# A change to a kernel

A Trainium2 kernel in raw Bass. Each change is traced through the code before it is run; then its result is given, and at the end why.

## The inputs

From the reference program:

~~~python
D_MODEL = 1024
BATCH = 1
SEQ = 256
DEPTH = 2
D_FF = 2816
NORM_EPS = 1e-6
LRU_WIDTH = 512
LRU_HEADS = 8
LRU_HEAD_DIM = LRU_WIDTH // LRU_HEADS
LRU_CONV_WIDTH = 4
LRU_C = 8.0
MLA_HEADS = 8
QK_NOPE_DIM = 64
QK_ROPE_DIM = 32
V_HEAD_DIM = 64
Q_LORA_RANK = 384
KV_LORA_RANK = 256
ROPE_THETA = 10000.0
Q_BLOCK = 128
CONV_CH = 512
CONV_WIDTH = 31
N_BRANCH = 3
IN_A = 2 * LRU_WIDTH
IN_B = Q_LORA_RANK + KV_LORA_RANK + QK_ROPE_DIM
IN_C = 2 * CONV_CH
IN_G = N_BRANCH * D_MODEL
D_IN = IN_A + IN_B + IN_C + IN_G
MAX_POS_OFFSET = 4096
N_HEADS = 16
HEAD_DIM = 64
ATTN_WIDTH = N_HEADS * HEAD_DIM
DILATED_PATTERNS = ((128, 1), (512, 4), (2048, 16))
N_GROUPS = len(DILATED_PATTERNS)
FOX_Q_BLOCK = 128
ROT_DIM = HEAD_DIM // 4
ROPE_THETA_2 = 500000.0
D_FF_2 = -(-8 * D_MODEL // (3 * 256)) * 256
RMS_EPS = 1e-6
NEG_INF = -1e30
N_MIXERS = 2
N_A_LAYERS = (DEPTH + 1) // 2
N_B_LAYERS = DEPTH // 2
_drawn_inputs = setup_inputs
def setup_inputs(seed=0):
    out = dict(first_inputs(seed))
    for name, value in second_inputs(seed + 1).items():
        if name != "x":
            out[name + "_2"] = value
    return out
def setup_inputs(seed=0):
    import zlib
    import numpy as np
    out = dict(_drawn_inputs(seed))
    spreads = {}
    factors = {'ffn1_norm': 3.658,
     'mix_norm': 2.968,
     'lru_b_gate': 8.0,
     'q_norm': 8.0,
     'kv_norm': 8.0,
     'conv_ln_g': 3.847,
     'conv_ln_b': 3.898,
     'ffn2_norm': 4.258,
     'a_norm_2': 6.989,
     'b_norm_2': 6.551,
     'ffn_norm_2': 2.667,
     'final_norm_2': 2.667}
    for name, (base, spread) in spreads.items():
        noise = np.random.default_rng([zlib.crc32(name.encode()), seed]).standard_normal(out[name].shape)
        drawn = base * np.exp(spread * noise) if base else spread * noise
        out[name] = __import__('jax').numpy.asarray(drawn.astype(out[name].dtype))
    for name, factor in factors.items():
        out[name] = (out[name] * factor).astype(out[name].dtype)
    return out
~~~

## The kernel

This version passes the check below. Parts that the changes do not touch are left out, as marked.

~~~python
from contextlib import ExitStack
import numpy as np
import concourse.bass as bass
from concourse import mybir
F32, F32R, BF16, I32 = mybir.dt.float32, mybir.dt.float32r, mybir.dt.bfloat16, mybir.dt.int32
ACT, ALU = mybir.ActivationFunctionType, mybir.AluOpType
AX = mybir.AxisListType.X
P = 128
S, D, DEPTH = 256, 1024, 2
RB = S // P
KT = D // P
FF = 2816
# ... lines 13 to 20 left out
EPS = 1e-6
NEG = -1e30
TWO_PI = 2.0 * np.pi
NORM_TURNS = [(f"norm{b}", "split") for b in range(4)]
# ... lines 25 to 84 left out
COUNTS = {
    "ffn": {"slot": 3 * UNITS, **turn_counts(FFN_TURNS), "x": 4, "norm": 1, "ffn": 1, "gain": 1},
    "mix": {**unit_counts(MIX_UNITS), **turn_counts(MIX_TURNS), "x": 4, "norm": 1, "mix": 1, "gain": 1},
    "fin": {"x": 4, "norm": 1},
    "dil": {**unit_counts(DIL_UNITS), **turn_counts(DIL_TURNS), "x": 4, "norm": 1, "head": NH, "gain": 1},
    "fox": {**unit_counts(FOX_UNITS), **turn_counts(FOX_TURNS), "x": 4, "norm": 1, "head": NH, "gain": 1},
}
KEYS = ("slot", "turn", "thi", "tdve", "tact", "x", "norm", "gain", "ffn", "unit", "udve", "uact", "mix", "head")
LAYER = ("ffn", "mix", "ffn")
TAIL = ("dil", "ffn", "fox", "ffn", "fin")
class Base:
    def __init__(self, at, layer, first, final, ffn_scale):
# ... lines 97 to 102 left out
        self.x, self.norm, self.gain, self.ffn, self.mix, self.head = (at[k] for k in ("x", "norm", "gain", "ffn", "mix", "head"))
# ... lines 104 to 112 left out
    for (before, b), (p, after) in zip(phases, phases[1:]):
        after.by_residue = p == "dil"
# ... lines 115 to 134 left out
def program(nc, w_stream, gains, vecs, gate_w, chunks, b_f, fins, consts, x_in, positions, out):
    ctx = ExitStack()
    with ctx:
        def sb(name, shape, dt=F32):
            return ctx.enter_context(nc.sbuf_tensor(name, shape, dt))
        def sem(name):
            return ctx.enter_context(nc.semaphore(name))
# ... lines 142 to 147 left out
        x = sb("x", [P, RB, D])
# ... lines 149 to 156 left out
        small = sb("small", [P, 256])
        arena = sb("arena", [P, 22600])
        psum = ctx.enter_context(nc.psum_tensor("psum", [P, 8, W], F32))
        def con_(n):
            return con[:, CON[n][0]:CON[n][0] + CON[n][1]]
        def vec_(n, i=0, m=1):
            return vec[:, VEC[n][0] + i:VEC[n][0] + i + m]
        ident = con_("ident")
        at = [0]
        def sm(n):
            at[0] += n
            return small[:, at[0] - n:at[0]]
        ss, rs, rs8, ss4, rs4 = sm(2), sm(2), sm(2), sm(4), sm(4)
        mhalf, lsc, lexp, lt = sm(8), sm(4), sm(4), sm(20)
        negmax, den, rden = sm(32), sm(32), sm(32)
        posf, bf_bc = sm(2), sm(NH)
        rs_res, rs_f, ss8, ss_f = sm(2), sm(2), sm(8), sm(4)
        posi = sb("posi", [P, RB], I32)
        mcos, msin = sb("mcos", [P, RB, ROPE // 2]), sb("msin", [P, RB, ROPE // 2])
        ang = sb("ang", [P, 4, RB * ROPE // 2])
        def region(start, *shape):
            n = int(np.prod(shape))
            a = arena[:, start:start + n]
            if len(shape) == 2:
                a = a.rearrange("p (a b) -> p a b", b=shape[1])
            if len(shape) == 3:
                a = a.rearrange("p (a b c) -> p a b c", b=shape[1], c=shape[2])
            return a
        o_merged, o_g, o_stage, o_pb = 0, 2048, 4096, 6144
        o_lru = o_pb + RB * (QR + KVR + ROPE)
        o_conv = o_lru + 4 * (S + LTAPS - 1) + 4 * 4 * S
        o_mla = o_conv + 4 * (S + TAPS - 1) + 4 * S + 2 * S
        merged, g_row, stage = region(o_merged, RB, D), region(o_g, 4, RB, W), region(o_stage, 2, RB, W)
        pb = region(o_pb, RB, QR + KVR + ROPE)
        q_row, k_row = region(o_merged, RB, MH, QK), region(o_stage, RB, MH, QK)
        xpad, xa = region(o_lru, 4, S + LTAPS - 1), region(o_lru + 1036, 4, S)
        gr, gi, gel = (region(o_lru + 1036 + n * 1024, 4, S) for n in (1, 2, 3))
        ltmp = region(o_lru, 4, S)
        bias_g = region(o_lru, RB, W)
        cpad, cacc = region(o_conv, 4, S + TAPS - 1), region(o_conv + 1144, 4, S)
        csq = region(o_conv, 4, S)
        crs = region(o_conv + 1144 + 1024, 2, S)
        ctap = region(o_conv + 1144 + 1024, 2, S)
        qT, kT = region(o_mla, MH, S), region(o_mla + 2048, MH, S)
        v_row = region(o_mla + 4096, RB, LRU)
        pm = [[region(o_mla + 5120 + 384 * b + 128 * rb, (rb + 1) * P) for rb in range(RB)] for b in range(2)]
        ptm = [region(at_, 3 * P) for at_ in (o_mla + 5888, o_mla + 6272)]
        gw = region(o_mla + 5120, 4, 2, P)
        o_junk = o_mla + 6272
        junk = arena[:, o_junk:o_junk + D]
        f_sg, f_h = region(o_mla, RB, 256), region(o_mla + 512, RB, 256)
        gfin = arena[:, o_g:o_g + D]
        d_stage = region(0, 2, RB, W)
        d_T = [region(2048 + 1536 * n, 6, S) for n in range(3)]
        d_v = [region(6656 + 768 * n, RB, GROUPS * P) for n in range(3)]
        d_p = [region(8960 + W * n, W) for n in range(2)]
        d_pt = [region(9984 + W * n, W) for n in range(2)]
        d_rot = [region(13056 + 128 * n, P) for n in range(4)]
        d_x = region(16384, RB, D)
        x_q, x_k = region(0, RB, NH, HD + 2), region(2112, RB, NH, HD + 2)
        x_v = region(4224, RB, D)
        x_qT, x_kT = region(6272, NH, S), region(10368, NH, S)
        x_p = [[region(14464 + 384 * b + 128 * rb, (rb + 1) * P) for rb in range(RB)] for b in range(2)]
        x_pt = [region(at_, 3 * P) for at_ in (15232, 17856)]
        x_o = region(15616, RB, D)
        x_lf = region(17664, 6, RB * NH)
        rscr = [region(o_junk + 256 * n, RB, MH, 16) for n in range(4)]
        loaded = [sem(f"loaded{r}") for r in range(3)]
        hi_done, lo_done, slot_used = sem("hi_done"), sem("lo_done"), sem("slot_used")
        turned, thi, tdve, tact = sem("turned"), sem("turn_hi"), sem("turn_dve"), sem("turn_act")
        x_done, ss_done, r_done = sem("x_done"), sem("ss_done"), sem("r_done")
        silu_done, h_row, ffn_out = sem("silu_done"), sem("h_row_done"), sem("ffn_out_in_psum")
        udve, uact = sem("unit_out_dve"), sem("unit_out_act")
        gain_in, vec_in, gw_in, fin_in = sem("gain_in"), sem("vec_in"), sem("gate_w_in"), sem("final_gain_in")
        bias_in = [sem(f"bias_in{r}") for r in range(3)]
        bias_used = sem("bias_used")
        pos_in, con_in, rest_in = sem("positions_in"), sem("first_constants_in"), sem("other_constants_in")
        x_loaded = [sem(f"x_in{c}") for c in range(2)]
        piece_in, piece_hi, piece_lo = [sem(f"first_piece_in{n}") for n in range(4)], sem("first_piece_hi"), sem("first_piece_lo")
        out_act, out_dve = sem("out_quarter_act"), sem("out_quarter_dve")
        masks_done, trig_act, trig_pool = sem("masks_done"), sem("trig_act"), sem("trig_pool")
        s_in, max_done, exp_done, p_turned = sem("scores_in_psum"), sem("max_done"), sem("exp_done"), sem("p_turned")
# ... lines 239 to 244 stand in the diff
        lam_dve, lam_act = sem("lambda_dve"), sem("lambda_act")
        pads, xpad_in, xa_done, gates_in, gates_out = sem("pads"), sem("xpad_in"), sem("xa_done"), sem("gates_in_psum"), sem("gates_out")
        tanh_done, sqrt_done, ya_f, ya_hi, ya_lo = (sem(n) for n in ("tanh_done", "sqrt_done", "ya_row", "ya_hi", "ya_lo"))
        sig_out, conv_done, mean_in, cent_done, sq_done, var_in, vare_done, rstd_done, cnorm_done, csilu_done, yc_hi, yc_lo = (
            sem(n) for n in ("glu_sig", "conv_done", "mean_in_psum", "centred", "sq_done", "var_in_psum", "var_eps",
                             "rstd_done", "conv_normed", "conv_silu", "yc_hi", "yc_lo"))
        rope_q, rope_k, conv_pool = sem("rope_q"), sem("rope_k"), sem("conv_pool")
        ix_done, scan_done = sem("i_times_x"), sem("scan_done")
        g_row_in, g_sig = sem("gate_row"), sem("gate_sig")
        merged_done, merged_two, bias_merged = sem("merged_done"), sem("merged_two_branches"), sem("conv_bias_merged")
        uk_in = sem("uk_in_psum")
        mla_s, mla_max, mla_exp, mla_rden, mla_normed = (sem(n) for n in ("mla_scores", "mla_max", "mla_exp", "mla_rden", "mla_normed"))
        mla_turned, mla_pt, mla_pv, mla_hi, mla_lo = (sem(n) for n in ("mla_p_turned", "mla_pt_out", "mla_pv", "mla_out_hi", "mla_out_lo"))
        rot_done, fox_act, fox_dve, fox_pe, fox_ones = sem("rot_done"), sem("fox_act"), sem("fox_dve"), sem("fox_c_in_psum"), sem("fox_ones")
        stored, pool_waits = sem("stored"), sem("pool_waits")
        phases, _ = bases()
        block = ctx.enter_context(nc.Block())
        bank = lambda b: psum[:, b]
        pair = lambda u: psum[:, 2 * (u % 2):2 * (u % 2) + 2]
        tbank = lambda t: psum[:, 6 + t % 2]
        def run_phases(eng, phase):
            for p, b in phases:
                phase(p, b)
        def ring(b, i):
            return (b.ring + i) % 3
        def third(b, i):
            return b.third + (b.ring + i) // 3
        def product_in(eng, b, units, name):
            eng.wait_ge(slot_used, b.slot + units.slots_upto(name))
        def unit_products(eng, b, j):
            eng.wait_ge(slot_used, b.slot + (2 if isinstance(j, int) and j == 0 else j * 3 + 1))
        def gate_up(b, j):
            if isinstance(j, int) and j == 0:
                return pair(1 if b.final else 0)
            return psum[:, 4:6]
        def h_of(b, j, part):
            t0 = 2 if isinstance(j, int) and j == UNITS - 1 else 0
            return braT[:, part, t0:t0 + 2]
        def mla_scores(h, rb):
            return psum[:, 6 + h % 2, rb * P:rb * P + (rb + 1) * P]
        def conv_acc(t):
            return psum[:, 4 + t // 2, (t % 2) * S:(t % 2 + 1) * S]
        def lru_gate(t):
            return psum[:, 6 + t // 2, (t % 2) * S:(t % 2 + 1) * S]
        def place(groups, bank0, h, rb):
            n = groups * (rb + 1) * P
            if groups == 1:
                return psum[:, bank0 + h % 2, rb * P:rb * P + n]
            if rb == 0:
                return psum[:, {4: 4, 6: 5}[bank0], 0:n]
            first_bank = {4: 2, 6: 6}[bank0]
            return psum[:, first_bank:first_bank + 2].rearrange("p a b -> p (a b)")[:, 0:n]
        def item(b, groups, h, rb):
            return (b.head + h) * 2 + (2 if groups == 1 else rb + 1)
        def signal(ins, what, groups, rb):
            if groups > 1:
                ins.then_inc(what, 1)
            elif rb == RB - 1:
                ins.then_inc(what, 2)
        def scores(groups, h, rb):
            return place(groups, 4, h, rb)
        def turned_p(groups, h, rb):
            return place(groups, 6, h, rb)
        def buffers(groups):
            return 2 if groups == 1 else 1
        def output_lag(groups):
            return 4 if groups == 1 else 2
        def o_banks(groups, round_):
            return psum[:, 2 - 2 * (round_ % 2):4 - 2 * (round_ % 2)] if groups == 1 else psum[:, 0:2]
        def by_token(b, ap):
            return ap.rearrange("p (m c) -> p c m", c=4) if b.by_residue else ap
        def in_order(b, ap):
            return ap.rearrange("p (c m) -> p c m", c=4) if b.by_residue else ap
        def dil_tiles(u, group):
            pair_, t, g = dil_chunks(u)[group[0]]
            first = "qk".index(t) * GROUPS + g
            return d_T[pair_ % 3][:, first:first + len(group)], [dil_chunks(u)[n][1] for n in group]
        def dil_bank(i):
            return (6 if i >= 4 * PAIRS - 2 else 4) + i % 2
        def dil_out_of(first):
# ... lines 325 to 400 left out
        def _(act):
# ... lines 402 to 425 left out
            def squares(b):
                act.wait_ge(x_done, b.x + 4)
                for rb in range(RB):
                    act.activation(junk, x[:, rb], ACT.Square, accum_out=ss[:, rb:rb + 1]).then_inc(ss_done, 1)
                    act.drain()
            def half_squares(n, of, done=None):
                for rb in range(RB):
                    src = (x, d_x)[of][:, rb, n * W:(n + 1) * W]
                    ins = act.activation(junk[:, 0:W], src, ACT.Square, accum_out=ss8[:, 4 * n + 2 * of + rb:4 * n + 2 * of + rb + 1])
                    if done and rb == RB - 1:
                        ins.then_inc(done, 2)
                    act.drain()
# ... lines 438 to 471 left out
            def ffn(b):
# ... lines 473 to 483 left out
                def silu(j):
                    unit_products(act, b, j)
                    for rb in range(RB):
                        act.activation(f_sg[:, rb], gate_up(b, j)[:, rb, 0:256], ACT.Silu, scale=rs[:, rb:rb + 1]).then_inc(silu_done, 1)
# ... lines 488 to 499 left out
                act.wait_ge(r_done, b.norm + 1)
# ... lines 501 to 511 left out
                if b.next and b.next.by_residue:
                    act.wait_ge(x_done, b.next.x + 2)
                    half_squares(0, 0)
# ... lines 515 to 520 left out
            def mix(b):
# ... lines 522 to 534 left out
                act.wait_ge(r_done, b.norm + 1)
# ... lines 536 to 590 left out
                rows("glu", [stage[:, 0, rb] for rb in range(RB)], rs)
# ... lines 592 to 598 left out
                rows("val", [stage[:, 1, rb] for rb in range(RB)], rs)
                upto(5)
                rows("pa0", [stage[:, 0, rb] for rb in range(RB)], rs)
# ... lines 602 to 606 left out
                rows("pa1", [stage[:, 1, rb] for rb in range(RB)], rs)
# ... lines 608 to 623 left out
                        upto(12)
                act.wait_ge(lat_row, M + 1)
                for n, (c0, c1) in enumerate(((0, QR), (QR, QR + KVR))):
                    for rb in range(RB):
                        act.activation(junk[:, 0:c1 - c0], pb[:, rb, c0:c1], ACT.Square, accum_out=ss4[:, 2 * n + rb:2 * n + rb + 1])
                        act.drain()
                act.sem_inc(lat_ss, 1)
                upto(13)
                act.wait_ge(lat_r, M + 1)
                rows("uq0", [q_row[:, rb, 0:4] for rb in range(RB)], rs4[:, 0:2])
                act.wait_ge(tanh_done, M + 1)
                act.activation(gr, gr, ACT.Sqrt).then_inc(sqrt_done, 1)
                rows("uq1", [q_row[:, rb, 4:8] for rb in range(RB)], rs4[:, 0:2])
                upto(14)
                rows("uk", [k_row[:, rb, :, 0:NOPE] for rb in range(RB)], rs4[:, 2:4])
                upto(15)
                rows("uv", [v_row[:, rb] for rb in range(RB)], rs4[:, 2:4])
                upto(16)
                gate_sigmoid(b, 0)
                act.wait_ge(ya_f, M + 1)
                act.activation(braT[:, 0], gel, ACT.Copy).then_inc(ya_hi, 1)
                upto(17)
                qk_out(0)
                qk_out(1)
                upto(18)
                qk_out(2)
                qk_out(3)
                gate_sigmoid(b, 1)
                upto(19)
                exp(0)
                normed(0)
                upto(20)
                turned_out(0)
                upto(21)
                o_hi(0)
                exp(1)
                normed(1)
                upto(22)
                turned_out(1)
                o_hi(1)
                upto(23)
                exp(2)
                normed(2)
                upto(24)
                turned_out(2)
                upto(25)
                o_hi(2)
                exp(3)
                normed(3)
                act.wait_ge(cent_done, M + 1)
                act.activation(csq, cacc, ACT.Square).then_inc(sq_done, 1)
                upto(26)
                turned_out(3)
                act.wait_ge(vare_done, M + 1)
                act.activation(crs[:, 1], crs[:, 0], ACT.Sqrt).then_inc(rstd_done, 1)
                upto(27)
                o_hi(3)
                upto(28)
                act.wait_ge(cnorm_done, M + 1)
                for t in range(4):
                    ins = act.activation(cacc[:, t], cacc[:, t], ACT.Silu, bias=vec_("lnb", t), scale=vec_("lng", t))
                ins.then_inc(csilu_done, 1)
                act.wait_ge(csilu_done, M + 1)
                act.activation(braT[:, 0], cacc, ACT.Copy).then_inc(yc_hi, 1)
                for n in range(2, 6):
                    gate_sigmoid(b, n)
                upto(31)
                for n in range(2):
                    hi_turns(b, plan, f"m{n}", xTh[:, 2 * n:2 * n + 2])
                upto(33)
                for n in range(2, 4):
                    hi_turns(b, plan, f"m{n}", xTh[:, 2 * n:2 * n + 2])
                upto(34)
                next_norm(b)
                upto(35)
            def gate_sigmoid(b, n):
                act.wait_ge(g_row_in, b.mix * 6 + n + 1)
                act.activation(g_row[:, G_BUFFER[n]], g_row[:, G_BUFFER[n]], ACT.Sigmoid).then_inc(g_sig, 1)
            def dil(b):
                plan, units = Order(DIL_TURNS), Order(DIL_UNITS)
# ... lines 704 to 710 stand in the diff
                def rows(u):
                    c0, c1 = (n * P for n in dil_run(u, "qk"))
                    unit_wait(b, units, f"u{u}")
                    if u >= 2:
                        act.wait_ge(turned, b.turn + plan.place(f"t{u - 2}.{len(dil_groups(u - 2)) - 1}") + 1)
                    for rb in range(RB):
                        ins = act.activation(d_stage[:, u % 2, rb, c0:c1], pair(u)[:, rb, c0:c1], ACT.Copy, scale=rs_res[:, rb:rb + 1])
                    ins.then_inc(uact, 1)
                def tiles_out(u, n):
                    name, group = f"t{u}.{n}", dil_groups(u)[n]
                    dst, kinds = dil_tiles(u, group)
                    act.wait_ge(turned, b.turn + plan.place(name) + 1)
                    pair_ = dil_chunks(u)[group[0]][0]
                    if pair_ >= 3:
                        act.wait_ge(s_in, b.head * 2 + 4 * (pair_ - 2))
                    src = tbank(plan.place(name))[:, 0:len(group) * S].rearrange("p (t s) -> p t s", s=S)
                    if len(set(kinds)) == 1:
                        act.activation(dst, src, ACT.Copy, scale=HD ** -0.5 if kinds[0] == "q" else 1.0).then_inc(tact, 1)
                    else:
                        act.activation(dst[:, 0], src[:, 0], ACT.Copy, scale=HD ** -0.5)
                        act.activation(dst[:, 1], src[:, 1], ACT.Copy).then_inc(tact, 1)
                def exp(i):
                    act.wait_ge(max_done, b.head * 2 + i + 1)
                    if i >= 2:
                        act.wait_ge(p_turned, b.head * 2 + i - 1)
                    act.activation(d_p[i % 2], bank(dil_bank(i)), ACT.Exp, bias=negmax[:, i:i + 1],
                                   accum_out=den[:, i:i + 1]).then_inc(exp_done, 1)
                def turned_out(i):
                    act.wait_ge(p_turned, b.head * 2 + i + 1)
                    if i >= 2:
                        act.wait_ge(pv_done, b.head * 2 + i - 1)
                    act.activation(d_pt[i % 2], bank(dil_bank(i)), ACT.Copy).then_inc(pt_act, 1)
                def o_hi(first):
                    act.wait_ge(pv_done, b.head * 2 + first + 2)
                    act.activation(dil_out_of(first)[0], dil_turned_out(first), ACT.Copy).then_inc(out_hi, 1)
                split(b, 0)
                for k in range(2 * NDIL):
                    u, half = divmod(k, 2)
                    if k == 2:
                        act.wait_ge(rs_moved, 1)
                    if k - 2 in DIL_TWO:
                        o_hi(DIL_TWO[k - 2])
                    if half == 0 and u:
                        rows(u - 1)
                    if k:
                        split(b, k)
                    if half and u:
                        tiles_out(u - 1, 0)
                    if k - 1 in DIL_TWO:
                        turned_out(DIL_TWO[k - 1])
                    if k in DIL_TWO:
                        exp(DIL_TWO[k])
                        exp(DIL_TWO[k] + 1)
                k, last = 2 * NDIL, 4 * (PAIRS - 1)
                o_hi(last - 2)
                rows(NDIL - 1)
                split(b, k)
                tiles_out(NDIL - 1, 0)
                split(b, k + 1)
                exp(last)
                exp(last + 1)
                turned_out(last)
                exp(last + 2)
                exp(last + 3)
                o_hi(last)
                turned_out(last + 2)
                o_hi(last + 2)
                split(b, k + 2)
                next_norm(b)
                split(b, k + 3)
            def fox(b):
                plan = Order(FOX_TURNS)
                units = Order(FOX_UNITS)
                done = [0]
                def upto(i):
                    while done[0] <= i:
                        split(b, done[0])
                        done[0] += 1
                if not b.early:
                    norm_hi(b, 0)
# ... lines 791 to 793 left out
                act.wait_ge(r_done, b.norm + 1)
# ... lines 795 to 802 left out
                for t, row, dst, scale in (("q", x_q, x_qT, rs8), ("k", x_k, x_kT, rs)):
# ... lines 804 to 827 left out
            def fin(b):
                def square(rb, c):
                    act.wait_ge(x_done, b.x + 2 * rb + c + 1)
                    n = 2 * rb + c
                    ins = act.activation(junk[:, 0:W], x[:, rb, c * W:(c + 1) * W], ACT.Square, accum_out=ss8[:, n:n + 1])
                    if c:
                        ins.then_inc(ss_done, 1)
                    act.drain()
                def out_left(rb):
                    act.wait_ge(r_done, b.norm + rb + 1)
                    act.wait_ge(xg_done, 4 + 2 * rb + 2)
                    act.activation(x[:, rb, 0:W], d_x[:, rb, 0:W], ACT.Copy, scale=rs[:, rb:rb + 1]).then_inc(out_act, 1)
# ... lines 840 to 851 left out
        def _(dve):
            TS, TT, STT = dve.tensor_scalar, dve.tensor_tensor, dve.scalar_tensor_tensor
# ... lines 854 to 886 left out
            def log1p(out_, e, z, y, p, plus):
                sign, term = plus
                TS(z, e, 2.0, None, ALU.add)
# ... lines 890 to 896 left out
                TS(p, y, 1.0 / 15, None, ALU.mult)
                for k in (13, 11, 9, 7, 5, 3):
                    dve.drain()
                    STT(p, p, 1.0 / k, y, ALU.add, ALU.mult)
                dve.drain()
                STT(p, p, 1.0, z, ALU.add, ALU.mult)
                dve.drain()
                return STT(out_, p, 2.0 * sign, term, ALU.mult, ALU.add)
            def residual(u0, scale, ready, quarters):
                for c, rb in quarters:
                    ready(c, rb)
                    xs = x[:, rb, c * W:(c + 1) * W]
                    STT(xs, pair(u0 + c)[:, rb], scale, xs, ALU.mult, ALU.add).then_inc(x_done, 1)
# ... lines 910 to 953 left out
            def ffn(b):
# ... lines 955 to 966 left out
                def h_rows(j):
                    for rb in range(RB):
                        dve.wait_ge(silu_done, b.ffn * (2 * UNITS) + j * 2 + (rb + 1))
                        ins = STT(f_h[:, rb], gate_up(b, j)[:, rb, 256:512], rs[:, rb:rb + 1], f_sg[:, rb], ALU.mult, ALU.mult)
# ... lines 971 to 1019 left out
            def mix(b):
# ... lines 1021 to 1027 left out
                def conv(n):
                    for _ in range(n):
# ... lines 1030 to 1036 left out
                        for t in range(CONV_DVE):
                            w, acc = vec_("dww", k * 4 + t), conv_acc(t)
                            if k == 0:
                                if t == 0:
                                    dve.drain()
                                ins = TS(acc, cpad[:, t, 0:S], w, vec_("dwb", t), ALU.mult, ALU.add)
                            else:
                                ins = STT(cacc[:, t] if k == TAPS - 1 else acc, cpad[:, t, k:k + S], w, acc, ALU.mult, ALU.add)
                        if k == TAPS - 1:
                            ins.then_inc(conv_done, 1)
                def biased(name, c, dst):
# ... lines 1048 to 1051 left out
                    for rb in range(RB):
                        ins = STT(dst[rb], pair(u)[:, rb, 0:n], rs[:, rb:rb + 1], bias[:, c % 3, 0:n], ALU.mult, ALU.add)
# ... lines 1054 to 1061 left out
                def merge(n):
# ... lines 1063 to 1073 left out
                    TT(merged[:, :, cols], merged[:, :, cols], g, ALU.add).then_inc(merged_done if n >= 4 else merged_two, 1)
                def lru_conv(ks):
                    for k in ks:
                        if k:
                            dve.drain()
                        for t in range(4):
                            w = vec_("lcw", k * 4 + t)
                            if k == 0:
                                TS(xa[:, t], xpad[:, t, 0:S], w, vec_("lcb", t), ALU.mult, ALU.add)
                            else:
                                ins = STT(xa[:, t], xpad[:, t, k:k + S], w, xa[:, t], ALU.mult, ALU.add)
# ... lines 1085 to 1110 left out
                TS(lsc, lam, -1.0, 0.0, ALU.mult, ALU.max)
                log1p(lt[:, 0:4], lt[:, 4:8], lt[:, 8:12], lt[:, 12:16], lt[:, 16:20], (1.0, lsc))
                dve.drain()
                TS(lsc, lt[:, 0:4], 4.0, None, ALU.mult)
                TS(lexp, lt[:, 0:4], -8.0, None, ALU.mult).then_inc(lam_dve, 1)
# ... lines 1116 to 1118 left out
                for n in range(2):
                    dve.wait_ge(turned, b.turn + (plan.place(f"val{n}") + 1))
                    for i in range(2):
                        t = 2 * n + i
                        ins = STT(cpad[:, t, TAPS - 1:], tbank(plan.place(f"val{n}"))[:, i * S:(i + 1) * S], vec_("b_pc", t), cacc[:, t],
                                  ALU.add, ALU.mult)
# ... lines 1125 to 1154 left out
                STT(gr, ltmp, 1.0, gr, ALU.add, ALU.mult)
# ... lines 1156 to 1160 left out
                for t in range(4):
                    ins = dve.tensor_tensor_scan(gr[:, t], ltmp[:, t], gi[:, t], 0.0, ALU.mult, ALU.add)
# ... lines 1163 to 1211 left out
                TS(crs[:, 0], psum[:, 5, 0:S], EPS, None, ALU.add).then_inc(vare_done, 1)
# ... lines 1213 to 1240 left out
            def dil(b):
                plan, units = Order(DIL_TURNS), Order(DIL_UNITS)
                norm_lo(b, 1)
                def v_out(u):
# ... lines 1245 to 1251 left out
                    for rb in range(RB):
                        ins = TS(d_v[pair_ % 3][:, rb, g * P:(g + run[1] - run[0]) * P], pair(u)[:, rb, run[0] * P:run[1] * P],
                                 rs_res[:, rb:rb + 1], None, ALU.mult)
                    ins.then_inc(udve, 1)
                def tiles_out(u, n):
# ... lines 1257 to 1265 left out
                    if len(set(kinds)) == 1:
                        TS(dst, src, HD ** -0.5 if kinds[0] == "q" else 1.0, None, ALU.mult).then_inc(tdve, 1)
                    else:
                        TS(dst[:, 0], src[:, 0], HD ** -0.5, None, ALU.mult)
# ... lines 1270 to 1278 left out
                def normed(i):
# ... lines 1280 to 1282 left out
                    TS(d_p[i % 2], d_p[i % 2], rden[:, i:i + 1], None, ALU.mult).then_inc(p_normed, 1)
# ... lines 1284 to 1328 left out
                def normed_residual(c):
                    for rb in range(RB):
                        ready(c, rb)
                        cols = slice(c * W, (c + 1) * W)
                        STT(x[:, rb, cols], d_x[:, rb, cols], rs_f[:, rb:rb + 1], pair(units.place("wo0") + c)[:, rb],
                            ALU.mult, ALU.add).then_inc(x_done, 1)
                normed_residual(0)
                next_norm(b)
                normed_residual(1)
                split(b, k + 3)
            def fox(b):
                plan, units = Order(FOX_TURNS), Order(FOX_UNITS)
                done = [0]
                def upto(i):
                    while done[0] <= i:
                        split(b, done[0])
                        done[0] += 1
                if not b.early:
                    norm_lo(b, 0)
                norm_lo(b, 1)
                upto(0)
                dve.wait_ge(r_done, b.norm + 1)
                unit_wait(b, units, "f")
                for rb in range(RB):
                    ins = STT(x_lf[:, 2, rb * NH:(rb + 1) * NH], pair(0)[:, rb, 0:NH], rs[:, rb:rb + 1], bf_bc, ALU.mult, ALU.add)
                ins.then_inc(udve, 1)
                dve.drain()
                STT(x_lf[:, 0], x_lf[:, 2], -1.0, x_lf[:, 2], ALU.mult, ALU.max).then_inc(fox_dve, 1)
                upto(1)
                dve.wait_ge(fox_act, 1)
                TS(x_lf[:, 2], x_lf[:, 2], 0.0, None, ALU.min)
                log1p(x_lf[:, 3], x_lf[:, 1], x_lf[:, 4], x_lf[:, 5], x_lf[:, 0], (-1.0, x_lf[:, 2])).then_inc(fox_dve, 1)
                for idx, (t, dst) in enumerate((("q", x_qT), ("q", x_qT), ("k", x_kT), ("k", x_kT))):
                    half = idx % 2
                    upto(2 * idx + 3)
                    for n in range(4 * half + 1, 4 * half + 4, 2):
                        copy_turn(b, plan, f"{t}{n}", dst[0:HD + 2, 2 * n:2 * n + 2], HD + 2)
                def v_out(n):
                    unit_wait(b, units, f"v{n}")
                    for rb in range(RB):
                        ins = TS(x_v[:, rb, n * W:(n + 1) * W], pair(units.place(f"v{n}"))[:, rb], rs[:, rb:rb + 1], None, ALU.mult)
                    ins.then_inc(udve, 1)
                upto(10)
                v_out(0)
                upto(12)
                def more(h):
                    if h == 1:
                        v_out(1)
                    if h == NH:
                        for n in range(2):
                            lo_turns(b, plan, f"o{n}", xTl[:, 2 * n:2 * n + 2], xTh[:, 2 * n:2 * n + 2], at_=4 + n)
                attention(b, NH, 0, 1, x_pt, x_o, more=more)
                for n in range(2, 4):
                    lo_turns(b, plan, f"o{n}", xTl[:, 2 * n:2 * n + 2], xTh[:, 2 * n:2 * n + 2])
                last = units.slots_upto("wo1") - 1
                def ready(c, rb):
                    dve.wait_ge(slot_used, b.slot + last + c)
                upto(last - 1)
                residual(units.place("wo0"), 1.0, ready, ((0, 0), (0, 1)))
                next_norm(b)
                residual(units.place("wo0"), 1.0, ready, ((1, 0), (1, 1)))
                upto(last)
            def fin(b):
                for rb in range(RB):
                    dve.wait_ge(r_done, b.norm + rb + 1)
                    dve.drain()
                    TS(x[:, rb, W:], d_x[:, rb, W:], rs[:, rb:rb + 1], None, ALU.mult).then_inc(out_dve, 1)
            dve.memset(ones[:], 1.0)
            dve.memset(mean_w[:], 1.0 / CONV)
            dve.wait_ge(x_loaded[0], 16)
            dve.sem_inc(x_done, 2)
            run_phases(dve, lambda p, b: {"ffn": ffn, "mix": mix, "dil": dil, "fox": fox, "fin": fin}[p](b))
        @block.gpsimd
        def _(pool):
            TS, TT = pool.tensor_scalar, pool.tensor_tensor
            def wait(what, count):
                pool.wait_ge(what, count)
                pool.sem_inc(pool_waits, 1)
            def rms(b):
                wait(ss_done, b.norm * 2 + 2)
                TS(rs, ss, 1.0 / D, EPS, ALU.mult, ALU.add)
                pool.drain()
                TT(rs, rs, mhalf[:, 0:2], ALU.pow)
# ... lines 1412 to 1433 stand in the diff
                TT(t[2], x2, cos, ALU.mult)
                TT(t[3], x1, sin, ALU.mult)
                pool.drain()
                TT(x1, t[0], t[1], ALU.subtract)
                return TT(x2, t[2], t[3], ALU.add)
            def mix(b):
                plan, units, M = Order(MIX_TURNS), Order(MIX_UNITS), b.mix
                wait(trig_act, 1)
                wait(x_done, b.x + 4)
                pool.memset(xpad[:, :, 0:LTAPS - 1], 0.0)
                pool.memset(cpad[:, :, 0:TAPS - 1], 0.0).then_inc(pads, 1)
                rms(b)
                done = [0]
                def taps(n):
                    for k in range(done[0], done[0] + n):
                        w, window = vec_("dww", k * 4 + CONV_DVE), cpad[:, CONV_DVE, k:k + S]
                        if k == 0:
                            TS(cacc[:, CONV_DVE], window, w, vec_("dwb", CONV_DVE), ALU.mult, ALU.add)
                        else:
                            TS(ctap[:, k % 2], window, w, None, ALU.mult)
                        pool.drain()
                        if k:
                            ins = TT(cacc[:, CONV_DVE], cacc[:, CONV_DVE], ctap[:, k % 2], ALU.add)
                        if k == TAPS - 1:
                            ins.then_inc(conv_pool, 1)
                    done[0] += n
                def with_conv_bias(c):
                    ch, g, cols = ROW_CHUNKS + c, g_row[:, G_BUFFER[4 + c]], slice(c * W, (c + 1) * W)
                    per = sum(k % 3 == ch % 3 for k in range(len(CHUNKS)))
                    wait(g_sig, M * 6 + 5 + c)
                    wait(bias_in[ch % 3], M * (16 * per) + 16 * (ch // 3 + 1))
                    TT(bias_g, over(bias[:, ch % 3], RB), g, ALU.mult)
                    pool.drain()
                    wait(merged_two, M * 2 + c + 1)
                    TT(merged[:, :, cols], merged[:, :, cols], bias_g, ALU.add).then_inc(bias_merged, 1)
                    pool.drain()
                wait(tdve, b.tdve + plan.upto("val1", "split", "dve"))
                taps(11)
                wait(lat_row, M + 1)
                t = [ang[:, n].rearrange("p (r n) -> p r n", r=RB) for n in range(4)]
                kpe = pb[:, :, QR + KVR:]
                rotate(kpe[:, :, 0:16], kpe[:, :, 16:32], mcos[:], msin[:], t)
                wait(lat_ss, M + 1)
                TS(rs4[:, 0:2], ss4[:, 0:2], 1.0 / QR, EPS, ALU.mult, ALU.add)
                TS(rs4[:, 2:4], ss4[:, 2:4], 1.0 / KVR, EPS, ALU.mult, ALU.add)
                pool.drain()
                TT(rs4, rs4, mhalf[:, 0:4], ALU.pow)
                pool.drain()
                TS(rs4[:, 0:2], rs4[:, 0:2], QK ** -0.5, None, ALU.mult).then_inc(lat_r, 1)
                wait(gates_out, M * 2 + 2)
                TT(gi, gi, xa, ALU.mult).then_inc(ix_done, 1)
                wait(turned, b.turn + (plan.place("gelu1") + 1))
                for rb in range(RB):
                    ins = pool.tensor_copy(k_row[:, rb, :, NOPE:QK], over(kpe[:, rb], MH))
                ins.then_inc(rope_k, 1)
                wait(uact, b.uact + units.upto("uq1", "act"))
                for rb in range(RB):
                    t = [rscr[n][:, rb] for n in range(4)]
                    ins = rotate(q_row[:, rb, :, NOPE:NOPE + 16], q_row[:, rb, :, NOPE + 16:QK], over(mcos[:, rb], MH), over(msin[:, rb], MH), t)
                ins.then_inc(rope_q, 1)
                wait(scan_done, M + 1)
                TT(gel, gr, gel, ALU.mult).then_inc(ya_f, 1)
                taps(TAPS - 11)
                with_conv_bias(0)
                with_conv_bias(1)
            def dil(b):
                units = Order(DIL_UNITS)
                wait(gain_in, b.gain * 16 + 16)
                TT(gain[:], gain[:], gain_f[:], ALU.mult).then_inc(gain_made, 1)
                double_rms(b)
                for u in range(NDIL):
                    c0, c1 = (n * P for n in dil_run(u, "qk"))
                    heads = (c1 - c0) // HD
                    wait(uact, b.uact + units.upto(f"u{u}", "act", "both"))
                    rows = d_stage[:, u % 2, :, c0:c1].rearrange("p r (h d) -> p r h d", d=HD)
                    cs, sn = (con_(n).rearrange("p (r n) -> p r n", r=RB).unsqueeze(2).to_broadcast([P, RB, heads, 8]) for n in ("dcos", "dsin"))
                    t = [d_rot[n][:, 0:RB * heads * 8].rearrange("p (r h n) -> p r h n", r=RB, h=heads) for n in range(4)]
                    rotate(rows[:, :, :, 0:8], rows[:, :, :, 8:16], cs, sn, t).then_inc(rot_done, 1)
            def fox(b):
                wait(x_done, b.x + 4)
# ... lines 1514 to 1516 left out
            pool.memset(mhalf, -0.5)
            wait(pos_in, 16)
            pool.tensor_copy(posf, posi[:])
            pool.drain()
            wait(con_in, 16)
            half_n = ROPE // 2
            for rb in range(RB):
                TS(ang[:, 0, rb * half_n:(rb + 1) * half_n], con_("invf"), posf[:, rb:rb + 1], None, ALU.mult)
            pool.drain()
            magic = 1.5 * 2.0 ** 23
            TS(ang[:, 1], ang[:, 0], 1.0 / TWO_PI, magic, ALU.mult, ALU.add)
            pool.drain()
            TS(ang[:, 1], ang[:, 1], magic, None, ALU.subtract)
# ... lines 1530 to 1532 left out
            for c in (c1, c2, c3):
                pool.drain()
                TS(ang[:, 2], ang[:, 1], -c, None, ALU.mult)
                pool.drain()
                TT(ang[:, 0], ang[:, 0], ang[:, 2], ALU.add)
            for op, sign in ((ALU.is_gt, 1.0), (ALU.is_lt, -1.0)):
                pool.drain()
                TS(ang[:, 2], ang[:, 0], sign * np.pi, -sign * TWO_PI, op, ALU.mult)
                pool.drain()
                TT(ang[:, 0], ang[:, 0], ang[:, 2], ALU.add)
            pool.drain()
            TS(ang[:, 0], ang[:, 0], 3.1415925, -3.1415925, ALU.min, ALU.max)
            pool.drain()
            TS(ang[:, 1], ang[:, 0], 0.0, None, ALU.max)
            TS(ang[:, 2], ang[:, 0], 0.0, None, ALU.min)
# ... lines 1548 to 1550 left out
            TS(ang[:, 1], ang[:, 1], -1.0, np.pi / 2, ALU.mult, ALU.add).then_inc(trig_pool, 1)
            def masks():
                wait(rest_in, 48)
# ... lines 1554 to 1560 left out
            def fin(b):
                for rb in range(RB):
                    wait(ss_done, b.norm * 2 + rb + 1)
                    r = rs[:, rb:rb + 1]
                    TT(r, ss8[:, 2 * rb:2 * rb + 1], ss8[:, 2 * rb + 1:2 * rb + 2], ALU.add)
                    pool.drain()
                    TS(r, r, 1.0 / D, EPS, ALU.mult, ALU.add)
                    pool.drain()
                    TT(r, r, mhalf[:, 0:1], ALU.pow).then_inc(r_done, 1)
            run_phases(pool, lambda p, b: {"ffn": ffn, "mix": mix, "dil": dil, "fox": fox, "fin": fin}[p](b))
        @block.tensor
        def _(pe):
# ... lines 1573 to 1611 left out
            def ffn(b):
# ... lines 1613 to 1618 left out
                def down_block(i, j, c, rb, more=0, start=False, stop=False):
# ... lines 1620 to 1623 left out
                    for t in range(2):
                        for k, (s, w) in enumerate(((hh, whi), (hh, wlo), (hl, whi))):
                            ins = pe.matmul(pair(c)[:, rb], s[:, t, rows], w[:, r, t * D + c * W:t * D + (c + 1) * W],
# ... lines 1627 to 1785 left out
            def mix(b):
# ... lines 1787 to 1896 left out
                for name, at_, done in (("uk", 0, uk_in), ("uv", W, slot_used)):
                    unit_free(b, units, name)
                    u = units.place(name)
                    ins = use(b, 15, [(3 + k, k * D + at_) for k in range(2)], W, lath, latl, never, lambda rb: pair(u)[:, rb], True, True)
# ... lines 1901 to 1942 left out
            def dil(b):
# ... lines 1944 to 1947 left out
                def residue_scales():
                    pe.wait_ge(r_done, b.norm + 1)
                    for blk in range(RB):
                        for c in range(2):
                            for rb in range(RB):
                                rows = slice(64 * c + 32 * rb, 64 * c + 32 * rb + 32)
                                ins = pe.matmul(psum[rows, 4, blk:blk + 1], ident[:, 2 * blk + c::4], rs[:, rb:rb + 1], start=True, stop=True)
# ... lines 1955 to 2126 left out
def weight_slots(a):
# ... lines 2128 to 2131 left out
    def ffn(w1, w2):
# ... lines 2133 to 2135 left out
        def down(j):
            yield tiles_of(w2, (2 * j, 2 * j + 1), 0, D)
# ... lines 2138 to 2142 left out
    def mix(n):
# ... lines 2144 to 2162 left out
        yield from unit(ukv, 0, D, per=2)
# ... lines 2164 to 2176 left out
    w = a["a_w_in_2"][0].reshape(D, GROUPS, 3, PAIRS, P)
# ... lines 2178 to 2216 left out
def kernel(**inputs):
# ... lines 2218 to 2269 left out
    args.append(nc.dram_tensor("out", (S, D), F32, kind="ExternalOutput").ap())
    program(nc, *args)
    r = run_bass_kernel_spmd(nc, [arrays], core_ids=[0])
    return r.results[0]["out"].reshape(1, S, D)
~~~

## The check

Each version is built for the chip and then run in the instruction-level simulator with its race detector on. The run must end, and the outputs must be finite and agree with the reference within bounds. A version can fail by a data race, a semaphore race, a deadlock, NaN or inf, wrong values, a read of memory that it has not written, or a refusal by the build. The simulator fills memory that was never written with NaN and refuses most reads of bytes that still belong to an earlier tile.

## Change 1, to the kernel above

~~~diff
--- before.py
+++ after.py
@@ -239,6 +239,7 @@
         pt_act, pt_dve = sem("pt_out_act"), sem("pt_out_dve")
         pv_done, o_done, item_out = sem("pv_done"), sem("o_row_done"), sem("dil_out_lo")
         p_normed, out_hi = sem("p_normed"), sem("dil_out_hi")
+        first_ss = sem("squares_but_the_last")
         rs_turned, rs_moved = sem("rs_by_residue_in_psum"), sem("rs_by_residue")
         gain_made, xg_done = sem("combined_gain"), sem("x_times_final_gain")
         lat_row, lat_ss, lat_r = sem("latent_row"), sem("latent_ss"), sem("latent_r")
@@ -704,7 +705,7 @@
                 act.wait_ge(x_done, b.x + 4)
                 half_squares(1, 0)
                 act.wait_ge(xg_done, 2)
-                half_squares(0, 1)
+                half_squares(0, 1, first_ss)
                 norm_hi(b, 1)
                 act.wait_ge(xg_done, 4)
                 half_squares(1, 1, ss_done)
@@ -1412,22 +1413,21 @@
                 pool.drain()
                 TS(rs8, rs, HD ** -0.5, None, ALU.mult).then_inc(r_done, 1)
             def double_rms(b):
-                wait(ss_done, b.norm * 2 + 2)
-                TT(ss_f, ss8[:, 0:4], ss8[:, 4:8], ALU.add)
+                wait(first_ss, 2)
+                TT(ss_f[:, 0:2], ss8[:, 0:2], ss8[:, 4:6], ALU.add)
                 pool.drain()
                 TS(rs_f, ss_f[:, 0:2], 1.0 / D, EPS, ALU.mult, ALU.add)
                 pool.drain()
+                TS(ss_f[:, 2:4], rs_f, EPS * D, None, ALU.mult)
+                pool.drain()
+                TT(ss_f[:, 2:4], ss_f[:, 2:4], ss8[:, 2:4], ALU.add)
                 TT(rs_f, rs_f, mhalf[:, 0:2], ALU.pow)
+                wait(ss_done, b.norm * 2 + 2)
+                TT(ss_f[:, 2:4], ss_f[:, 2:4], ss8[:, 6:8], ALU.add)
                 pool.drain()
-                TT(rs, rs_f, rs_f, ALU.mult)
+                TS(rs, ss_f[:, 2:4], 1.0 / D, None, ALU.mult)
                 pool.drain()
-                TT(rs, rs, ss_f[:, 2:4], ALU.mult)
-                pool.drain()
-                TS(rs, rs, 1.0 / D, EPS, ALU.mult, ALU.add)
-                pool.drain()
-                TT(rs, rs, mhalf[:, 0:2], ALU.pow)
-                pool.drain()
-                TT(rs, rs, rs_f, ALU.mult).then_inc(r_done, 1)
+                TT(rs, rs, mhalf[:, 0:2], ALU.pow).then_inc(r_done, 1)
             def rotate(x1, x2, cos, sin, t):
                 TT(t[0], x1, cos, ALU.mult)
                 TT(t[1], x2, sin, ALU.mult)
~~~

### Trace

1. The diff, hunk by hunk.
 - Hunk 1 adds a semaphore `first_ss`.
 - Hunk 2, Activation queue in `dil`: `half_squares(0, 1)` gains the signal `first_ss`.
 - Hunk 3, Pool queue, `double_rms`: the single wait on `ss_done` becomes `wait(first_ss, 2)` followed later by `wait(ss_done, ...)`. The arithmetic on `ss_f`, `rs_f` and `rs` is rearranged. Buffers: `ss8`, `ss_f`, `rs_f`, `rs`, all in `small`. No PSUM and no shape change.

2. Semaphore `first_ss`. In `half_squares`, `if done and rb == RB - 1: ins.then_inc(done, 2)` with RB = 2 gives one increment of 2, on the rb = 1 activation. TAIL holds `"dil"` once and `first_ss` has no other user, so the value goes from 0 to 2 once and the absolute wait for 2 matches it. The printed semaphore declarations amount to little over a hundred, against the 256 on the core, of which some are reserved. This closes.

3. Which bytes are ready at `first_ss` = 2? The column is `4 * n + 2 * of + rb`.
 - (n=0, of=0) gives columns 0 and 1.
 - (1,0) gives 4 and 5.
 - (0,1) gives 2 and 3.
 - (1,1) gives 6 and 7.
 The first two calls precede the third on the Activation queue, and every activation has `act.drain()` after it. At the increment, columns 0 to 5 are written. The Pool part before the second wait reads 0:2, 4:6 and 2:4 only. Columns 6:8 are read after `wait(ss_done, b.norm * 2 + 2)`. The concurrent Activation writes to 6 and 7 are disjoint from those early reads. This closes.

4. Could the new wait deadlock? Activation reaches `first_ss` after `act.wait_ge(xg_done, 2)`. Pool does the `gain_made` product before `double_rms`, as before, and now waits for an event earlier than the `ss_done` it used to wait for. Nothing it waits for needs `r_done` from this call in the printed lines. No cycle appears.

5. Are the values the same? Let v = sum(x²)/D + EPS, which is `rs_f` before the power, and let q be the sum of squares over `d_x`.
 - Old: rs = (q / (v·D) + EPS)^-0.5 · v^-0.5 = (q/D + EPS·v)^-0.5.
 - New: `ss_f[:, 2:4]` = v·EPS·D, plus `ss8[2:4]`, plus `ss8[6:8]`, giving v·EPS·D + q. Multiplied by 1/D this is EPS·v + q/D, and then the power -0.5 is taken.
 The results are identical up to rounding. `rs_f` still ends as v^-0.5 for `normed_residual`. Operands are fp32 [P, 2] in SBUF, and the operations are the same `ALU` members already used on Pool. This closes.

6. Pool instruction order in the new `double_rms`, with its drains:
 a. `TT(ss_f[:, 0:2], ...)`, drain.
 b. `TS(rs_f, ss_f[:, 0:2], ...)`, drain.
 c. `TS(ss_f[:, 2:4], rs_f, EPS * D, ...)`, drain.
 d. `TT(ss_f[:, 2:4], ss_f[:, 2:4], ss8[:, 2:4], ALU.add)`.
 e. `TT(rs_f, rs_f, mhalf[:, 0:2], ALU.pow)`.
 f. `wait(ss_done, ...)`.
 g. `TT(ss_f[:, 2:4], ss_f[:, 2:4], ss8[:, 6:8], ALU.add)`, drain.
 h. `TS(rs, ...)`, drain.
 i. `TT(rs, ...pow)` with `r_done`.
 For e: it reads b's result past two drains, and its write follows c's read of `rs_f` past one drain. That is ordered. From a to c, g to h and h to i each dependency has its drain.

7. Question: what orders d with g? Instruction g reads and rewrites `ss_f[:, 2:4]`, which d writes. Between them stand e and `wait`, with no `pool.drain()`. The helper is `pool.wait_ge(what, count)` and `pool.sem_inc(pool_waits, 1)`. The wait is on `ss_done`, which Activation raises from `half_squares(1, 1, ss_done)`. That call depends on `xg_done`, not on d, so its arrival says nothing about d's completion.

8. Could `sem_inc(pool_waits, 1)` stand in for a drain? The Trainium skill's PSUM page says that a sequencer-only increment follows dispatch, not completion, and is no completion signal, while a drain waits for the engine to go idle. In addition, nothing printed waits on `pool_waits`. It therefore does not order d with g.

9. Could the intervening instruction e suffice? The measurement that one intervening operation removes staleness is for the Vector engine. On Pool, the skill's GPSIMD page says that consecutive instructions are not a barrier between cores, and that completion gates only what waits on the instruction's semaphore. Here each core rereads its own 16 partitions, so a stale value on silicon is not established by that page. The check, however, looks for an ordering between accesses, and neither a drain nor a semaphore supplies one. In the kernel, `with_conv_bias` keeps `pool.drain()` between the write and the read of `bias_g` even though `wait(merged_two, ...)` stands there too. `lru_conv` drains between taps although three other operations intervene. Activation waits on its own `csilu_done` before rereading `cacc`. In those places a wait for another engine, or an operation in between, was not taken as ordering. The d to g pair remains open: a read-after-write and a write-after-write on the same 8 bytes per partition.

10. Remaining places, briefly. The first write of `rs` still follows `wait(ss_done, ...)`, as in the old version, so earlier readers of `rs` meet it no sooner. The drain after g also covers e before `r_done`, so the Vector engine's later reads of `rs_f` are ordered. No other gap appears.

11. Weighing. Arithmetic, counts, columns and build legality hold. The one fault is on every schedule in program order: instructions d and g on Pool touch `ss_f[:, 2:4]` with no drain and no completion wait between them. In-order simulation would probably give right values, so the race detector is the likely first reporter. The residual doubt is whether it treats Pool operations on the same partitions as ordered. The forecast is a data race.

Verdict before the run: it fails with a data race (chance of passing: 19 in 100).

### Result

The version failed with a data race.

~~~text
RaceCondition: Single-core race (core 0)
READ(small) without proper synchronization with prior op WRITE(small) which is Pool instruction #237, but this READ is only synchronized with Pool instructions through #236.
Prior Instruction I-5248 :  PL TensorTensor out=[dt.float32@small_set+178:[[256, 128], [1, 2]]] in=[dt.float32@small_set+178:[[256, 128], [1, 2]], dt.float32@small_set+170:[[256, 128], [1, 2]]] op=AluOpType.add 
Current Instruction I-5252 :  PL TensorTensor out=[dt.float32@small_set+178:[[256, 128], [1, 2]]] in=[dt.float32@small_set+178:[[256, 128], [1, 2]], dt.float32@small_set+174:[[256, 128], [1, 2]]] op=AluOpType.add 
~~~

## Trying a fix

Step 7 found this fault. Instruction I-5248 is its d, Pool instruction #237, writing `small` at +178, which is `ss_f[:, 2:4]`; I-5252 is its g, ordered only through #236. A `pool.drain()` before g must supply the order; placed after e, it precedes the wait.

~~~diff
--- before.py
+++ after.py
@@ -1423,4 +1423,5 @@
                 TT(ss_f[:, 2:4], ss_f[:, 2:4], ss8[:, 2:4], ALU.add)
                 TT(rs_f, rs_f, mhalf[:, 0:2], ALU.pow)
+                pool.drain()
                 wait(ss_done, b.norm * 2 + 2)
                 TT(ss_f[:, 2:4], ss_f[:, 2:4], ss8[:, 6:8], ALU.add)
~~~

The added drain makes d and e complete before g, so both the read and the rewrite of `ss_f[:, 2:4]` are ordered. It changes no count and no space, and it waits only for Pool's own work, so it adds no deadlock. The remaining dependencies in `double_rms` already have drains, and the arithmetic is equal up to rounding. What remains is a second fault that the first one hid, perhaps in left-out lines. Chance of passing: 90 in 100.

The patched version passed the check.

The run confirms that the missing order between d and g was the only fault the check meets; the patched version was not run on a chip. The patch cures it and keeps the early start on `first_ss`. The drain also holds g for e, whose result g does not use. "must supply the order" is too strong: a wait on d's own completion semaphore would also do. The printed lines show no other place to mend.

## Why change 1 failed

The deciding rule follows from the message and the repair together: in this check a Pool read must be synchronized with the Pool write it depends on, by a drain, as in the repair, or by a wait that can pass only after that write has completed. Before the change the one `ss_done` wait stood first and a `pool.drain()` stood before each operation that used an earlier one's result.

Harm on a chip is unclear. Both operands start at the same partition, so each Q7 core rereads its own share; the staleness that step 9 cites is for partitions that another core wrote. On a chip the patch may therefore do no more than quiet the check.

The trace in hindsight. The forecast was right. Step 7 decided it, by showing that the `ss_done` wait does not cover the pair.

Step 8 correctly ruled out the `pool_waits` increment. Step 9 rested its last link on analogy with other places in the kernel, a guess about the checker; the result settles that doubt, since one intervening Pool operation and a wait on another engine did not count as ordering.

Step 4 rested partly on left-out lines, as it says "in the printed lines"; the patched version, which keeps the new wait, shows that it does not deadlock in the simulator. The columns of step 3 and the arithmetic of step 5 recount correctly.

To carry over. When a Pool sequence is split around a wait for another engine, check that each value written before the wait and read after it has in between a drain or a wait that can pass only after the write has completed; a wait for another engine that does not depend on the write, and an unrelated operation, do not order Pool with itself in this check.
